# A change to a kernel

A Trainium2 kernel in Tile for eight cores. Each change is traced through the code before it is run; then its result is given, and at the end why.

## The inputs

From the reference program:

~~~python
D_MODEL = 1024
BATCH = 1
SEQ = 512
DEPTH = 1
HEAD_DIM = 64
N_MIX_HEADS = D_MODEL // HEAD_DIM
HEADS_PER_MIXER = N_MIX_HEADS // 4
GROUP_WIDTH = HEADS_PER_MIXER * HEAD_DIM
Q_BLOCK = 128
MOBA_BLOCK = 256
MOBA_TOPK = 3
MLA_Q_RANK = D_MODEL // 4
MLA_KV_RANK = D_MODEL // 8
MLA_NOPE = HEAD_DIM
MLA_ROPE = HEAD_DIM // 2
MLA_V = HEAD_DIM
ROPE_THETA = 10000.0
DILATED_BRANCHES = ((128, 1), (512, 4), (2048, 16))
SWA_WINDOW = 128
SWA_KV_HEADS = 2
SWA_KV_WIDTH = SWA_KV_HEADS * HEAD_DIM
D_FF = 4 * D_MODEL
EPS = 1e-6
NEG = -1e30
COL_WIDTHS = (GROUP_WIDTH, GROUP_WIDTH, GROUP_WIDTH,
              MLA_Q_RANK, MLA_KV_RANK, MLA_ROPE,
              GROUP_WIDTH, GROUP_WIDTH, GROUP_WIDTH,
              GROUP_WIDTH, SWA_KV_WIDTH, SWA_KV_WIDTH)
IN_COLS = sum(COL_WIDTHS)
kernel_name = "hybrid_parallel_moba_mla_dilated_swa"
_drawn_inputs = setup_float32
def setup_float32(seed: int = 0) -> dict:
    key = jax.random.key(0)
    ks = jax.random.split(key, 24)
    f = jnp.float32
    H = HEADS_PER_MIXER
    w = lambda k, shape, fan_in: jax.random.normal(k, shape, f) * (fan_in ** -0.5)
    g = lambda k, shape: 1.0 + 0.02 * jax.random.normal(k, shape, f)
    return {
        "x": jax.random.normal(ks[0], (BATCH, SEQ, D_MODEL), f),
        "attn_norm_g": g(ks[1], (DEPTH, D_MODEL)),
        "w_in": w(ks[2], (DEPTH, D_MODEL, IN_COLS), D_MODEL),
        "moba_q_g": g(ks[3], (DEPTH, HEAD_DIM)),
        "moba_k_g": g(ks[4], (DEPTH, HEAD_DIM)),
        "mla_qlat_g": g(ks[5], (DEPTH, MLA_Q_RANK)),
        "mla_kvlat_g": g(ks[6], (DEPTH, MLA_KV_RANK)),
        "mla_w_uq": w(ks[7], (DEPTH, MLA_Q_RANK, H * (MLA_NOPE + MLA_ROPE)), MLA_Q_RANK),
        "mla_w_ukv": w(ks[8], (DEPTH, MLA_KV_RANK, H * (MLA_NOPE + MLA_V)), MLA_KV_RANK),
        "mla_q_g": g(ks[9], (DEPTH, MLA_NOPE + MLA_ROPE)),
        "mla_k_g": g(ks[10], (DEPTH, MLA_NOPE + MLA_ROPE)),
        "dil_q_g": g(ks[11], (DEPTH, HEAD_DIM)),
        "dil_k_g": g(ks[12], (DEPTH, HEAD_DIM)),
        "swa_q_g": g(ks[13], (DEPTH, HEAD_DIM)),
        "swa_k_g": g(ks[14], (DEPTH, HEAD_DIM)),
        "swa_sinks": 0.5 * jax.random.normal(ks[15], (DEPTH, H), f),
        "group_out_g": g(ks[16], (DEPTH, 4, GROUP_WIDTH)),
        "w_o": w(ks[17], (DEPTH, D_MODEL, D_MODEL), D_MODEL),
        "mlp_norm_g": g(ks[18], (DEPTH, D_MODEL)),
        "w_up": w(ks[19], (DEPTH, D_MODEL, D_FF), D_MODEL),
        "w_down": w(ks[20], (DEPTH, D_FF, D_MODEL), D_FF),
    }
def setup_float32(seed=0):
    import zlib
    import numpy as np
    out = dict(_drawn_inputs(seed))
    spreads = {}
    factors = {'moba_q_g': 8.0,
     'moba_k_g': 8.0,
     'mla_qlat_g': 7.415,
     'mla_kvlat_g': 4.609,
     'mla_q_g': 6.94,
     'mla_k_g': 7.186,
     'dil_q_g': 8.0,
     'dil_k_g': 8.0,
     'swa_q_g': 8.0,
     'swa_k_g': 8.0,
     'swa_sinks': 8.0,
     'group_out_g': 3.773,
     'mlp_norm_g': 3.826}
    for name, (base, spread) in spreads.items():
        noise = np.random.default_rng([zlib.crc32(name.encode()), seed]).standard_normal(out[name].shape)
        drawn = base * np.exp(spread * noise) if base else spread * noise
        out[name] = __import__('jax').numpy.asarray(drawn.astype(out[name].dtype))
    for name, factor in factors.items():
        out[name] = (out[name] * factor).astype(out[name].dtype)
    return out
def setup_inputs():
    return {k: jnp.asarray(v).astype(jnp.bfloat16) for k, v in setup_float32(0).items()}
~~~

## The kernel

This version passes the check below.

~~~python
import numpy as np
import ml_dtypes
from contextlib import ExitStack
from concourse import mybir, bass
BF = mybir.dt.bfloat16
F16 = mybir.dt.float16
F32 = mybir.dt.float32
I32 = mybir.dt.int32
ACT = mybir.ActivationFunctionType
ALU = mybir.AluOpType
AXL = mybir.AxisListType
G8 = [list(range(8))]
EPS = 1e-6
NEG = -1e30
bf16 = ml_dtypes.bfloat16
def input_shard_spec():
    ab = ("core_a", "core_b")
    al = ("core_a", "core_b", "hbm")
    return {
        "mla_w_uq": (None, None, ab),
        "mla_w_ukv": (None, None, ab),
        "swa_sinks": (None, ab),
        "w_up": (None, None, al),
        "w_down": (None, al, None),
    }
def _consts():
    idx = np.arange(1, 13, dtype=np.float32).reshape(4, 3)
    slopes = np.exp2(-8.0 * idx / 12).astype(np.float32)
    i = np.arange(128)
    pos = np.arange(512).astype(np.float32)
    q, k = i[:, None], i[None, :]
    tri = np.where(k <= q, 0.0, NEG)
    prev = np.where(k > q, 0.0, NEG)
    dil = np.zeros((128, 512))
    for d in range(4):
        rel = q - k + d * 128
        c = ((rel <= 128) * 1 + (rel % 4 == 0) * 1 + (rel % 16 == 0) * 1) * (rel >= 0)
        dil[:, (3 - d) * 128:(4 - d) * 128] = np.where(c > 0, np.log(np.maximum(c, 1)), NEG)
    inv = 1.0 / (10000.0 ** (np.arange(0, 32, 2, dtype=np.float32) / 32))
    ang = pos[None, :] * inv[:, None]
    c, s = np.cos(ang), np.sin(ang)
    cs = np.concatenate([c, c, -s, s], 0).astype(np.float32)
    al = np.zeros((4, 9, 512), np.float32)
    ks = np.zeros((4, 6, 513), np.float32)
    qs = np.ones((4, 6, 512), np.float32)
    for h in range(4):
        for m in range(3):
            v = (slopes[h, m] * pos).astype(np.float32)
            for j in range(3):
                hi = v.astype(np.float16).astype(np.float32)
                al[h, m * 3 + j] = hi
                v = v - hi
        ks[h, 0:3, 0:512] = qs[h, 3:6] = al[h, 6:9]
        ks[h, 3:6, 512] = 1
    p = np.arange(128)
    g = (p[:, None] % 32 == p[None, :] % 32) * 1.0
    sel = np.zeros((128, 4, 64))
    for t in range(4):
        sel[p, t, t * 16 + p % 16] = 1
    dup = np.zeros((128, 128))
    for r in range(64):
        dup[64 + r, r % 32] = dup[64 + r, 32 + r % 32] = 1
    am = np.concatenate([prev, tri, dup[:, 0:64]], 1)
    bm = np.concatenate([tri, dil], 1)
    gl = np.concatenate([g, sel.reshape(128, 256)], 1)
    return (np.eye(128).astype(bf16), am.astype(bf16), bm.astype(bf16), gl.astype(bf16),
            cs, al[:, 0:6].astype(np.float16), ks.astype(np.float16), qs.astype(np.float16))
def kernel(tc, ins, outs):
    nc = tc.nc
    out = outs[0][0]
    id_d, am_d, bm_d, gl_d, cs_d, al_d, ks_d, qs_d = [
        nc.inline_tensor(a, name="kc%d" % i) for i, a in enumerate(_consts())]
    x = ins["x"][0]
    w_in = ins["w_in"][0].rearrange("(k p) c -> p k c", p=128)
    with ExitStack() as st_:
        st_.enter_context(tc.manual_schedule())
        sb = st_.enter_context(tc.sbuf_pool(name="sb", bufs=1))
        wk = st_.enter_context(tc.sbuf_pool(name="wk", bufs=2))
        ps = st_.enter_context(tc.psum_pool(name="ps", bufs=1))
        dma = nc.sync.dma_start
        pdma = nc.gpsimd.dma_start
        identt = sb.tile([128, 128], BF, name="ident")
        nc.scalar.dma_start(out=identt[:], in_=id_d[:, :])
        ident = identt[:]
        xb = sb.tile([128, 4, 1024], BF, name="xb")
        grA = sb.tile([8, 128], BF, name="grA")
        nc.scalar.dma_start(out=grA[:], in_=ins["attn_norm_g"][0].rearrange("(k p) -> k p", p=128))
        grK = sb.tile([3, 128], BF, name="grK")
        grR = sb.tile([3, 128], BF, name="grR")
        grM = sb.tile([2, 128], BF, name="grM")
        sk = sb.tile([65, 1], BF, name="sk")
        grL = sb.tile([16, 128], BF, name="grL")
        pdma(out=grK[0:1, :], in_=ins["mla_kvlat_g"][:, :])
        pdma(out=grK[1:3, :], in_=ins["mla_qlat_g"][0].rearrange("(k p) -> k p", p=128))
        pdma(out=grM[0:1, 0:96], in_=ins["mla_q_g"][:, :])
        pdma(out=grM[1:2, 0:96], in_=ins["mla_k_g"][:, :])
        for m, nm in enumerate(("moba", "dil", "swa")):
            pdma(out=grR[m:m + 1, 0:64], in_=ins[nm + "_q_g"][:, :])
            pdma(out=grR[m:m + 1, 64:128], in_=ins[nm + "_k_g"][:, :])
        wl = sb.tile([128, 8, 448], BF, name="wl")
        dma(out=wl[:, 0:4, 0:416], in_=w_in[:, 0:4, 768:1184])
        ones5 = sb.tile([128, 512], BF, name="ones")
        nc.vector.memset(ones5[:], 1.0)
        ones = ones5[:, 0:128]
        pid = nc.partition_id()
        h = pid // 2
        b = pid % 2
        xo = sb.tile([64, 1024], BF, name="xo")
        dma(out=xo[:], in_=x.rearrange("(t r a) c -> r t a c", t=4, r=8)[bass.ds(pid, 1)][0])
        dma(out=wl[:, 4:8, 0:416], in_=w_in[:, 4:8, 768:1184])
        for i in range(4):
            dma(out=xb[:, i, :], in_=x[i * 128:(i + 1) * 128, :])
        nc.scalar.preload_act_table_set("natural_log_exp_and_others")
        xsp = sb.tile([128, 8, 4, 32], BF, name="xsp")
        nc.gpsimd.memset(xsp[:], 0.0)
        onef = sb.tile([128, 1], F32, name="onef")
        nc.gpsimd.memset(onef[:], 1.0)
        epsc = sb.tile([128, 1], F32, name="epsc")
        nc.vector.memset(epsc[:], EPS)
        bd64 = sb.tile([128, 128], BF, name="bd64")
        nc.vector.memset(bd64[:], 0.0)
        nc.vector.memset(bd64[0:64, 0:64], 1 / 64)
        nc.vector.memset(bd64[64:128, 64:128], 1 / 64)
        ones96 = sb.tile([128, 128], BF, name="ones96")
        nc.vector.memset(ones96[:], 0.0)
        nc.vector.memset(ones96[0:96], 1.0)
        o96s = sb.tile([96, 128], BF, name="o96s")
        nc.vector.memset(o96s[:], 1 / 96)
        latSi = sb.tile([128, 4, 32], I32, name="latS")
        latS = latSi[:].bitcast(F16)
        nc.vector.memset(latSi[0:64, 3, :], 0)
        kT = [sb.tile([70, 513], F16, name="kT%d" % m) for m in range(2)]
        qT = [sb.tile([70, 512], F16, name="qT%d" % m) for m in range(2)]
        for m in range(2):
            nc.vector.memset(qT[m][64:67], 1.0)
        nc.vector.memset(kT[0][0:64, 512:513], 0.0)
        def gains(dst, n, *rows, tag="st", bufs=1):
            pg_ = ps.tile([128, 16], BF, name="pgf", tag=tag, bufs=bufs)
            o = 0
            for r, k in rows:
                nc.tensor.transpose(pg_[:, o:o + k], r, ident[0:k, 0:k])
                o += k
            nc.vector.tensor_copy(dst, pg_[:, 0:n])
        def dummies(n):
            pw = ps.tile([128, 512], F32, name="pw", tag="mm", bufs=3)
            for _ in range(n):
                nc.tensor.matmul(pw[:, 0:128], ones, ones, start=True, stop=True)
        gal = sb.tile([128, 11], F32, name="gal")
        def warm(n):
            pw = ps.tile([128, 512], F32, name="pw", tag="mm", bufs=3)
            for _ in range(n):
                nc.tensor.matmul(pw[:], ones, ones5[:], start=True, stop=True)
        ga, glt = gal[:, 0:8], gal[:, 8:11]
        xg = sb.tile([128, 8, 4, 128], F16, name="xg")
        rx = sb.tile([128, 4], F32, name="rx")
        def row_d3():
            d3s.clear()
            d3 = sb.tile([3, 512], BF, name="d3")
            nc.gpsimd.tensor_copy(d3[:].rearrange("p (t r a) -> p t r a", t=4, r=8), latAi[:].bitcast(BF)[0:3, :, 3, :].rearrange("p r (t a) -> p t r a", t=4))
            d3s.append(d3)
            return d3
        def row_rx(d3):
            prx = ps.tile([128, 4], F32, name="prx", tag="o", bufs=2)
            for i in range(4):
                nc.tensor.matmul(prx[:, i:i + 1], d3[:, i * 128:(i + 1) * 128], ones[0:3, 0:1], start=True, stop=True)
            lnx = sb.tile([128, 4], F32, name="lnx")
            nc.scalar.activation(lnx[:], prx[:], ACT.Ln)
            nc.scalar.activation(rx[:], lnx[:], ACT.Exp, scale=-0.5)
        e3 = sb.tile([3, 128], BF, name="e3")
        nc.vector.memset(e3[:], EPS)
        def x_T(i, tag="tp", bufs=2):
            tp = ps.tile([128, 8, 128], BF, name="tp", tag=tag, bufs=bufs)
            for k in range(8):
                nc.tensor.transpose(tp[:, k, :], xb[:, i, k * 128:(k + 1) * 128], ident)
            return tp
        def x_ev(i, tp, lo=0, hi=8):
            nc.vector.tensor_tensor(xg[:, lo:hi, i, :], tp[:, lo:hi, :], ga[:, lo:hi].unsqueeze(2).to_broadcast([128, hi - lo, 128]), ALU.mult)
        def x_ev_act(i, tp):
            for k in range(8):
                nc.scalar.activation(xg[:, k, i, :], tp[:, k, :], ACT.Copy, scale=ga[:, k:k + 1])
        xk = lambda k: xg[:, k].rearrange("p b c -> p (b c)")
        soi = sb.tile([128, 4, 66], I32, name="soi")
        so = soi[:].bitcast(BF)
        soq = soi[:].bitcast(F32)[:, :, 64:66]
        wo = sb.tile([128, 2, 4, 1024], BF, name="wo")
        wu = sb.tile([128, 8, 512], BF, name="wu")
        wd = sb.tile([128, 4, 1024], BF, name="wd")
        gls = sb.tile([128, 384], BF, name="gls")
        def late_loads():
            dma(out=gls[:], in_=gl_d[:, :])
            wod = ins["w_o"][0].rearrange("(m2 bb h d) c -> m2 bb d h c", m2=2, bb=2, h=4)
            for bb in range(2):
                for m2 in range(2):
                    dma(out=wo[m2 * 64:(m2 + 1) * 64, bb], in_=wod[m2, bb])
            dma(out=wu[:], in_=ins["w_up"][0].rearrange("(k p) c -> p k c", p=128))
            dma(out=wd[:], in_=ins["w_down"][0].rearrange("(k p) c -> p k c", p=128))
        def rsq(dst, src, bias=None):
            lnt = wk.tile([128, 512], F32, name="ln")
            ln = lnt[:, 0:src.shape[-1]]
            if bias is None:
                nc.scalar.activation(ln, src, ACT.Ln)
            else:
                nc.scalar.activation(ln, src, ACT.Ln, bias=bias)
            nc.scalar.activation(dst, ln, ACT.Exp, scale=-0.5)
        def qk_block(dst, w, i):
            for k in range(8):
                nc.tensor.matmul(dst, w[:, k, :], xg[:, k, i, :], start=(k == 0), stop=(k == 7))
        def qk_pass(w, gq, gk, qT, kT, pqk=None, split=False, tag="st", bufs=1):
            if pqk is None:
                pqk = ps.tile([128, 512], F32, name="pqk", tag="st", bufs=1)
                for i in range(4):
                    qk_block(pqk[:, i * 128:(i + 1) * 128], w, i)
                    if i < 3:
                        yield
            sqm = wk.tile([128, 512], BF, name="sq", tag="sq", bufs=3)
            nc.scalar.activation(sqm[:], pqk[:], ACT.Square)
            yield
            st = ps.tile([128, 512], F32, name="st", tag=tag, bufs=bufs)
            nc.tensor.matmul(st[:], e3[:], d3s[0][:], start=True, stop=False)
            nc.tensor.matmul(st[:], bd64[:], sqm[:], start=False, stop=True)
            ri = wk.tile([128, 512], F32, name="rinv", tag="rinv")
            ln = wk.tile([128, 512], F32, name="ln")
            nc.scalar.activation(ln[:], st[:], ACT.Ln)
            if split:
                yield
            nc.scalar.activation(ri[:], ln[:], ACT.Exp, scale=-0.5)
            yield
            nc.vector.scalar_tensor_tensor(kT[0:64, 0:512], pqk[64:128], gk, ri[64:128], ALU.mult, ALU.mult)
            yield
            nc.vector.scalar_tensor_tensor(qT[0:64], pqk[0:64], gq, ri[0:64], ALU.mult, ALU.mult)
            yield
        d3s = []
        def qk_half(hf, p2, gq, gk, qT, kT, tag="o", bufs=2):
            c = slice(hf * 256, hf * 256 + 256)
            sqm = wk.tile([128, 256], BF, name="sqh")
            nc.scalar.activation(sqm[:], p2, ACT.Square)
            yield
            st = ps.tile([128, 256], F32, name="sth", tag=tag, bufs=bufs)
            nc.tensor.matmul(st[:], e3[:], d3s[0][:, c], start=True, stop=False)
            nc.tensor.matmul(st[:], bd64[:], sqm[:], start=False, stop=True)
            ri = wk.tile([128, 512], F32, name="rinv", tag="rinv")
            rsq(ri[:, 0:256], st[:])
            yield
            nc.vector.scalar_tensor_tensor(kT[0:64, c], p2[64:128], gk, ri[64:128, 0:256], ALU.mult, ALU.mult)
            nc.vector.scalar_tensor_tensor(qT[0:64, c], p2[0:64], gq, ri[0:64, 0:256], ALU.mult, ALU.mult)
            yield
        def v_block(pv, wv, i):
            for k in range(8):
                nc.tensor.matmul(pv[:, i, :], xg[:, k, i, :], wv(k), start=(k == 0), stop=(k == 7))
        def v_rows(vt, wv, tag="o", bufs=2):
            pv = ps.tile([128, 4, 64], F32, name="pv", tag=tag, bufs=bufs)
            for i in range(4):
                v_block(pv, wv, i)
                yield
            v_ev(vt, pv)
            yield
        def v_ev(vt, pv):
            nc.vector.tensor_tensor(vt, pv[:], rx[:].unsqueeze(2).to_broadcast([128, 4, 64]), ALU.mult)
        def unit(m, t, qT, kT, vt, lo, mask, sink=False, rq=None):
            n = (t + 1 - lo) * 128
            e = n + sink
            S = ps.tile([128, 512], F32, name="S", tag="mm", bufs=3)
            qs = qT[:, t * 128:(t + 1) * 128]
            d = max(n - mask.shape[-1], 0)
            if d:
                nc.tensor.matmul(S[:, 0:d], qs, kT[:, lo * 128:lo * 128 + d], start=True, stop=True)
            nc.tensor.matmul(S[:, d:n], qs, kT[:, lo * 128 + d:(t + 1) * 128], start=True, stop=False)
            nc.tensor.matmul(S[:, d:n], ident, mask[:, mask.shape[-1] - (n - d):], start=False, stop=True)
            if sink:
                nc.tensor.matmul(S[:, n:e], qs, kT[:, 512:513], start=True, stop=True)
            yield
            nm = wk.tile([128, 1], F32, name="nm", bufs=4)
            nc.vector.tensor_reduce(nm[:], S[:, 0:e], AXL.X, ALU.max, negate=True)
            if rq is not None:
                nc.vector.tensor_tensor(nm[:], nm[:], rq[:, t:t + 1], ALU.mult)
            P = wk.tile([128, 512], BF, name="P", bufs=3)
            l = wk.tile([128, 1], F32, name="l", bufs=4)
            if rq is not None:
                nc.scalar.activation(P[:, 0:e], S[:, 0:e], ACT.Exp, bias=nm[:], scale=rq[:, t:t + 1], accum_out=l[:])
            else:
                nc.scalar.activation(P[:, 0:e], S[:, 0:e], ACT.Exp, bias=nm[:], accum_out=l[:])
            yield
            yield
            pt = ps.tile([128, 4, 128], BF, name="pt", tag="tp", bufs=2)
            nb = n // 128
            for j in range(nb):
                nc.tensor.transpose(pt[:, j, :], P[:, j * 128:(j + 1) * 128], ident)
            PT = wk.tile([128, 4, 128], BF, name="PT", bufs=3)
            nc.vector.tensor_copy(PT[:, 0:nb, :], pt[:, 0:nb, :])
            rl = wk.tile([128, 1], F32, name="rl", bufs=4)
            nc.vector.reciprocal(rl[:], l[:])
            yield
            po = ps.tile([128, 64], F32, name="po", tag="o", bufs=2)
            for j in range(nb):
                nc.tensor.matmul(po[:], PT[:, j, :], vt(lo + j), start=(j == 0), stop=(j == nb - 1))
            ov = so[:, t, m * 64:(m + 1) * 64]
            nc.scalar.activation(ov, po[:], ACT.Copy, scale=rl[:])
            yield
            j2 = wk.tile([128, 64], BF, name="j2")
            nc.vector.scalar_tensor_tensor(j2[:], ov, 1.0, ov, ALU.mult, ALU.mult, accum_out=soq[:, t, m:m + 1])
            yield
        def pipeline(units):
            live = []
            units = list(units)
            while units or live:
                if units:
                    for u in units.pop(0):
                        live.insert(0, u)
                for u in list(live):
                    if next(u, "end") == "end":
                        live.remove(u)
        def run(*seq):
            for g in seq:
                next(g)
        def role_a():
            wq = sb.tile([128, 8, 128], BF, name="wqA")
            dma(out=wq[:, :, 0:64], in_=w_in[:, :, bass.ds(h * 64 + 1952, 64)])
            dma(out=wq[:, :, 64:128], in_=w_in[:, :, bass.ds((h // 2) * 64 + 2208, 64)])
            wuq = sb.tile([128, 2, 128], BF, name="wuq")
            dma(out=wuq[:, :, 0:96], in_=ins["mla_w_uq"][0].rearrange("(k p) c -> p k c", p=128))
            wukv = sb.tile([128, 128], BF, name="wukv")
            dma(out=wukv[:], in_=ins["mla_w_ukv"][0])
            cs = sb.tile([128, 512], F32, name="cs")
            dma(out=cs[64:128], in_=cs_d[:, :])
            am = sb.tile([128, 320], BF, name="am")
            wv = sb.tile([128, 8, 64], BF, name="wvA")
            dma(out=am[:], in_=am_d[:, :])
            dma(out=kT[0][64:70, :], in_=ks_d[bass.ds(h, 1)][0])
            dma(out=qT[0][64:70, :], in_=qs_d[bass.ds(h, 1)][0])
            dma(out=sk[64:65, :], in_=ins["swa_sinks"][0:1, :])
            nc.gpsimd.memset(wv[0:1, 0, 0:1], 0.0)
            dma(out=wv[:], in_=w_in[:, :, bass.ds((h // 2) * 64 + 2336, 64)])
            tri, prevtri, dup = am[:, 128:256], am[:, 0:256], am[:, 256:320]
            nc.gpsimd.tensor_copy(wuq[:, :, 96:112], wuq[:, :, 80:96])
            nc.gpsimd.tensor_copy(wuq[:, :, 112:128], wuq[:, :, 64:80])
            nc.gpsimd.tensor_copy(kT[0][64:65, 512:513], sk[64:65, :])
            csg = sb.tile([128, 512], F32, name="csg")
            nc.vector.tensor_scalar(csg[64:128], cs[64:128], gr[64:128, 1:2], None, ALU.mult)
            lat = lambda c, lo=0, hi=128: latA[lo:hi, :, c, :].rearrange("p r (t a) -> p t r a", t=4)
            o4 = lambda ap: ap.rearrange("p (t r a) -> p t r a", t=4, r=8)
            kvn = sb.tile([128, 512], F16, name="kvn")
            sqk = wk.tile([128, 512], BF, name="sq", tag="sq", bufs=3)
            d3 = row_d3()
            nc.gpsimd.tensor_copy(o4(kvn[:]), lat(0))
            gate()
            late_loads()
            pn = ps.tile([128, 512], F32, name="pn", tag="mm", bufs=3)
            nc.tensor.matmul(o4(pn[0:64, :]), wukv[:, 0:64], lat(0), start=True, stop=True)
            nc.scalar.activation(sqk[0:64], pn[0:64], ACT.Square)
            pq = ps.tile([128, 512], F32, name="pq", tag="mm", bufs=3)
            for j in range(2):
                nc.tensor.matmul(o4(pq[:]), wuq[:, j, :], lat(1 + j), start=(j == 0), stop=(j == 1))
            sqq = wk.tile([128, 512], BF, name="sq", tag="sq", bufs=3)
            nc.scalar.activation(sqq[:], pq[:], ACT.Square, scale=float(96 ** -0.5))
            krc = sb.tile([128, 512], F16, name="krc")
            nc.vector.tensor_tensor(o4(sqk[64:96]), lat(3, 64, 96), lat(3, 64, 96), ALU.mult)
            nc.vector.tensor_tensor(o4(krc[64:128]), lat(3, 64), o4(csg[64:128]), ALU.mult)
            st = ps.tile([128, 512], F32, name="st", tag="mm", bufs=3)
            nc.tensor.matmul(st[:], o96s[0:96], sqk[0:96], start=True, stop=True)
            nc.tensor.matmul(pn[64:128, :], dup[64:128, :], krc[64:128], start=True, stop=True)
            rk = wk.tile([128, 512], F32, name="rinv", tag="rinv")
            rsq(rk[:], st[:], bias=epsc[:])
            prq = ps.tile([128, 4], F32, name="prq", tag="o", bufs=2)
            for i in range(4):
                nc.tensor.matmul(prq[:, i:i + 1], sqq[:, i * 128:(i + 1) * 128], ones96[:, 0:1], start=True, stop=True)
            lnq = sb.tile([128, 4], F32, name="lnq")
            nc.scalar.activation(lnq[:], prq[:], ACT.Ln, bias=epsc[:])
            rq = sb.tile([128, 4], F32, name="rq")
            nc.scalar.activation(rq[:], lnq[:], ACT.Exp, scale=-0.5)
            pvm = ps.tile([128, 4, 64], F32, name="pvm", tag="tp", bufs=2)
            for i in range(4):
                nc.tensor.matmul(pvm[:, i, :], kvn[:, i * 128:(i + 1) * 128], wukv[:, 64:128], start=True, stop=True)
            row_rx(d3)
            p2 = [ps.tile([128, 256], F32, name="pqs%d" % f, tag=g, bufs=n) for f, (g, n) in enumerate((("st", 1), ("o", 2)))]
            blk = lambda i: qk_block(p2[i // 2][:, (i % 2) * 128:(i % 2) * 128 + 128], wq, i)
            h0, h1 = [qk_half(f, p2[f][:], gs[0:64, 3:4], gr[64:128, 4:5], qT[0], kT[0], "tp", 2) for f in range(2)]
            blk(0)
            blk(1)
            vt = sb.tile([128, 4, 64], BF, name="vtA")
            vg = v_rows(vt[:], lambda k: wv[:, k], "st", 1)
            qTm = sb.tile([128, 512], F16, name="qTm")
            nc.vector.scalar_tensor_tensor(qTm[64:128], pq[64:128], gs[64:128, 0:1], cs[64:128], ALU.mult, ALU.mult)
            nc.vector.tensor_scalar(qTm[0:64], pq[0:64], gs[0:64, 0:1], None, ALU.mult)
            kTm = sb.tile([128, 512], F16, name="kTm")
            nc.vector.scalar_tensor_tensor(kTm[:], pn[:], gk1[:], rk[:], ALU.mult, ALU.mult)
            vm = sb.tile([128, 4, 64], BF, name="vm")
            us = [unit(0, t, qTm, kTm, lambda j: vm[:, j, :], 0, tri, rq=rq) for t in range(4)]
            us += [unit(1, t, qT[0], kT[0], lambda j: vt[:, j, :], max(t - 1, 0), prevtri, sink=True) for t in range(4)]
            u0, u1, u2, u3, u4 = us[0:5]
            run(h0, u0, u1)
            nc.vector.tensor_copy(vm[:], pvm[:])
            run(u0, h0, u2)
            blk(2)
            run(u1, u2, h0, u0, u0)
            blk(3)
            run(h1, u3, u1, u1, h1, u3, u4, vg, vg, u4, vg, vg, u2, u2, u0, h1, vg, u1, gl_gen())
            pipeline([[u0, u1, u2, u3, u4, us[5]], [us[6]], [us[7]]])
        def role_b():
            wq = [sb.tile([128, 8, 128], BF, name="wqB%d" % m) for m in range(2)]
            wv = sb.tile([128, 8, 2, 64], BF, name="wvB")
            bm = sb.tile([128, 640], BF, name="bm")
            dma(out=bm[:, 0:128], in_=bm_d[:, 0:128])
            for m, o in enumerate((0, 1184)):
                if m:
                    nc.gpsimd.memset(wq[1][0:1, 0, 0:1], 0.0)
                dma(out=wq[m][:, :, 0:64], in_=w_in[:, :, bass.ds(h * 64 + o, 64)])
                dma(out=wq[m][:, :, 64:128], in_=w_in[:, :, bass.ds(h * 64 + o + 256, 64)])
                dma(out=kT[m][64:67, 0:512], in_=al_d[bass.ds(h, 1)][0][m * 3:m * 3 + 3, :])
                dma(out=wv[:, :, m, :], in_=w_in[:, :, bass.ds(h * 64 + o + 512, 64)])
            dma(out=bm[:, 128:640], in_=bm_d[:, 128:640])
            vt = sb.tile([128, 2, 4, 64], BF, name="vtB")
            p2 = [ps.tile([128, 256], F32, name="pqh%d" % f, tag=g, bufs=n) for f, (g, n) in enumerate((("mm", 3), ("tp", 2)))]
            hq = [qk_half(f, p2[f][:], gs[0:64, 1:2], gr[64:128, 2:3], qT[0], kT[0]) for f in range(2)]
            qk1 = qk_pass(wq[1], gs[0:64, 2:3], gr[64:128, 3:4], qT[1][0:67], kT[1][0:67, 0:512], None, True, "mm", 3)
            blk = lambda i: qk_block(p2[i // 2][:, (i % 2) * 128:(i % 2) * 128 + 128], wq[0], i)
            blk(0)
            blk(1)
            blk(2)
            next(hq[0])
            d3 = row_d3()
            gate()
            late_loads()
            next(hq[0])
            blk(3)
            next(hq[1])
            next(hq[1])
            row_rx(d3)
            next(hq[0])
            v0 = v_rows(vt[:, 0], lambda k: wv[:, k, 0, :], "o", 2)
            v1 = v_rows(vt[:, 1], lambda k: wv[:, k, 1, :], "o", 2)
            us = [unit(m, t, qT[m][0:67], kT[m][0:67, 0:512], lambda j, m=m: vt[:, m, j, :], 0, bm[:, 0:128] if m == 0 else bm[:, 128:640])
                  for m in range(2) for t in range(4)]
            k = qk1
            u0, u1, u2, u3, u4, u5 = us[0:6]
            run(k, u0, u1, u0, hq[1], u1, k, u0, u0, k, u2, u2, u1, u1, k, u3, v0, v0, u3, k, v0, v0, k, v0, u2, u2, u0,
                k, u3, u3, k, u1, v1, v1, v1, v1, v1, u0, u1, u2, u4, u5, u4, u3, gl_gen())
            pipeline([[u2, u3, u4, u5, us[6]], [us[7]]])
        def gate():
            nc.gpsimd.tensor_copy(wo[0:1, 0, 0, 0:1], latA[0:1, 0, 0, 0:1])
            pdma(out=grL[0:8, :], in_=ins["mlp_norm_g"][0].rearrange("(k p) -> k p", p=128))
            gog = ins["group_out_g"][0].rearrange("(m2 bb) (h d) -> m2 bb h d", m2=2, h=4)
            for m2 in range(2):
                for bb in range(2):
                    pdma(out=grL[8 + bb * 4:12 + bb * 4, m2 * 64:(m2 + 1) * 64], in_=gog[m2, bb])
        r1i = sb.tile([128, 4, 66], I32, name="r1i")
        r1 = r1i[:].bitcast(BF)
        latAi = sb.tile([128, 8, 4, 32], I32, name="latA")
        latA = latAi[:].bitcast(F16)
        ev = [sb.tile([128, 8, 2, 64], BF, name="ev%d" % j) for j in range(4)]
        r3 = [sb.tile([128, 1024], BF, name="r3_%d" % t) for t in range(3)]
        r3h = [sb.tile([128, 512], BF, name="r3h%d" % t) for t in range(2)]
        fah = [sb.tile([128, 512], BF, name="fah%d" % t) for t in range(2)]
        fa = [sb.tile([128, 1024], BF, name="fa%d" % t) for t in range(3)]
        r2A = sb.tile([128, 4], F32, name="r2A")
        gl = sb.tile([128, 16], F32, name="gl")
        gsumf = sb.tile([128, 128], F32, name="gsumf")
        def gl_gen():
            gains(gl[:], 16, (grL[:], 16), tag="o", bufs=2)
            glb = sb.tile([128, 8], BF, name="glb")
            nc.gpsimd.tensor_scalar(gsumf[:], gls[:, 0:128], 1.0 / 256, None, ALU.mult)
            nc.gpsimd.tensor_copy(glb[:], gl[:, 0:8])
            for k in range(8):
                nc.gpsimd.tensor_tensor(wu[:, k, :], wu[:, k, :], glb[:, k:k + 1].to_broadcast([128, 512]), ALU.mult)
            yield
        with tc.collective(replica_groups=G8, shared_outs=[latAi[:], r1i[:]] + [e[:] for e in ev] + [r[:] for r in r3] + [r[:] for r in fa + r3h + fah] + [r2A[:]], sems=17) as cc:
            S_ = list(cc.sems)
            dummies(22)
            gains(gal[:], 11, (grA[:], 8), (grK[:], 3))
            pxo = ps.tile([128, 8, 64], BF, name="pxo", tag="tp", bufs=2)
            for k in range(8):
                nc.tensor.transpose(pxo[:, k, :], xo[:, k * 128:(k + 1) * 128], ident[0:64, 0:64])
            dummies(9)
            cpw = lambda kk: [nc.vector.tensor_copy(wl[:, kk * 4:kk * 4 + 4, o:o + 16], wl[:, kk * 4:kk * 4 + 4, i:i + 16]) for o, i in ((416, 400), (432, 384))]
            cpw(0)
            xgo = sb.tile([128, 8, 64], F16, name="xgo")
            xoT = sb.tile([128, 8, 64], BF, name="xoT")
            for k in (0, 4):
                nc.vector.tensor_tensor(xgo[:, k:k + 4], pxo[:, k:k + 4], ga[:, k:k + 4].unsqueeze(2).to_broadcast([128, 4, 64]), ALU.mult)
            junk = wk.tile([128, 1024], BF, name="junk")
            sso = sb.tile([64, 1], F32, name="sso")
            nc.scalar.activation(junk[0:64], xo[:], ACT.Square, accum_out=sso[:])
            lno = sb.tile([64, 1], F32, name="lno")
            nc.scalar.activation(lno[:], sso[:], ACT.Ln, bias=epsc[0:64], scale=1.0 / 1024)
            rxo = sb.tile([64, 3], F32, name="rxo")
            nc.scalar.activation(rxo[:, 2:3], lno[:], ACT.Exp, scale=-0.5)
            nc.scalar.activation(xoT[:].rearrange("p k c -> p (k c)"), pxo[:].rearrange("p k c -> p (k c)"), ACT.Copy)
            ms = sb.tile([64, 2], F32, name="ms")
            m3 = sb.tile([64, 3], BF, name="m3")
            nc.vector.tensor_scalar(ms[:, 0:1], sso[:], 1.0 / 1024, EPS, ALU.mult, ALU.add)
            nc.vector.tensor_copy(m3[:, 0:1], ms[:, 0:1])
            cpw(1)
            nc.vector.tensor_tensor(ms[:, 1:2], ms[:, 0:1], m3[:, 0:1], ALU.subtract)
            nc.vector.tensor_copy(m3[:, 1:2], ms[:, 1:2])
            for j in range(2):
                nc.vector.scalar_tensor_tensor(rxo[:, j:j + 1], rxo[:, 2:3], 1.0 / (128 << j), rxo[:, 2:3], ALU.mult, ALU.mult)
            nc.vector.tensor_tensor(m3[:, 2:3], ms[:, 1:2], m3[:, 1:2], ALU.subtract)
            dl = sb.tile([64, 3, 64], F16, name="dl")
            nc.vector.tensor_scalar(dl[:, 2, :], ident[0:64, 0:64], rxo[:, 2:3], None, ALU.mult)
            plat = ps.tile([64, 448], F32, name="plat", tag="mm", bufs=3)
            for k in range(8):
                nc.tensor.matmul(plat[:], xgo[:, k, :], wl[:, k, :], start=(k == 0), stop=(k == 7))
            tp0 = x_T(0)
            tp1 = x_T(1)
            latr = sb.tile([64, 448], F16, name="latr")
            nc.vector.tensor_copy(latr[:, 256:448], plat[:, 256:448])
            nc.vector.tensor_copy(latr[:, 0:256], plat[:, 0:256])
            ssl = sb.tile([64, 2], F32, name="ssl")
            jl = sb.tile([64, 384], BF, name="jl")
            nc.scalar.activation(jl[:, 256:384], latr[:, 256:384], ACT.Square, accum_out=ssl[:, 0:1])
            nc.vector.scalar_tensor_tensor(jl[:, 0:256], latr[:, 0:256], 1.0, latr[:, 0:256], ALU.mult, ALU.mult, accum_out=ssl[:, 1:2])
            lnl = sb.tile([64, 2], F32, name="lnl")
            for j in range(2):
                nc.scalar.activation(lnl[:, j:j + 1], ssl[:, j:j + 1], ACT.Ln, bias=epsc[0:64], scale=rxo[:, j:j + 1])
            rl_ = sb.tile([64, 2], F32, name="rl_")
            nc.scalar.activation(rl_[:], lnl[:], ACT.Exp, scale=-0.5)
            plt = ps.tile([128, 4, 64], F32, name="plt", tag="o", bufs=2)
            pl3 = ps.tile([128, 64], F32, name="pl3", tag="st", bufs=1)
            nc.tensor.matmul(pl3[0:3, :], m3[:], ident[0:64, 0:64], start=True, stop=True)
            nc.tensor.matmul(pl3[64:128, :], latr[:, 384:448], dl[:, 2, :], start=True, stop=True)
            nc.gpsimd.tensor_copy(grM[:, 96:112], grM[:, 80:96])
            nc.gpsimd.tensor_copy(grM[:, 112:128], grM[:, 64:80])
            gr = sb.tile([128, 5], F32, name="gr")
            nc.scalar.activation(latSi[:].bitcast(BF)[0:3, 3, :], pl3[0:3, :], ACT.Copy)
            nc.scalar.activation(latS[64:128, 3, :], pl3[64:128, :], ACT.Copy)
            dummies(4)
            for j in range(2):
                nc.vector.tensor_scalar(dl[:, j, :], ident[0:64, 0:64], rl_[:, j:j + 1], rxo[:, 2:3], ALU.mult, ALU.mult)
            nc.tensor.matmul(plt[:, 0, :], latr[:, 256:384], dl[:, 0, :], start=True, stop=True)
            for j in range(2):
                nc.tensor.matmul(plt[:, 1 + j, :], latr[:, j * 128:(j + 1) * 128], dl[:, 1, :], start=True, stop=True)
            nc.vector.tensor_tensor(latS[:, 0:3, :], plt[:, 0:3, :], glt.unsqueeze(2).to_broadcast([128, 3, 64]), ALU.mult)
            tp2 = x_T(2, "mm", 3)
            inc = cc.remote_dma_broadcast_einops(latAi[:].rearrange("p r k c -> p r (k c)"), latSi[:].rearrange("p k c -> p (k c)"), remote_sem=S_[8], repeat="R p f -> S p R f")
            cc.wait_inc(S_[8], inc, acquire=[latAi[:]])
            x_ev(0, tp0)
            gains(gr[:], 5, (grM[:], 2), (grR[:], 3))
            gs = sb.tile([128, 4], F32, name="gs")
            nc.gpsimd.tensor_scalar(gs[:, 0:1], gr[:, 0:1], float(96 ** -0.5), None, ALU.mult)
            nc.gpsimd.tensor_scalar(gs[0:64, 1:4], gr[0:64, 2:5], 0.125, None, ALU.mult)
            gk1 = sb.tile([128, 1], F32, name="gk1")
            nc.gpsimd.memset(gk1[64:128], 1.0)
            nc.gpsimd.tensor_copy(gk1[0:64], gr[0:64, 1:2])
            x_ev_act(2, tp2)
            dummies(8)
            tp3 = x_T(3)
            x_ev(1, tp1)
            x_ev(3, tp3)
            with tc.If(b == 1) as cmp:
                role_b()
            with cmp.Else():
                role_a()
            sel = gls[:, 128:144]
            inc = cc.remote_dma_broadcast_einops(r1i[:], soi[:], remote_sem=S_[0], rearrange="R (S a) t f -> S (R a) t f")
            cc.wait_inc(S_[0], inc, acquire=[r1i[:]])
            warm(6)
            pg = ps.tile([128, 8], F32, name="pg", tag="st", bufs=1)
            nc.tensor.matmul(pg[:].rearrange("p (t m) -> p t m", t=4), gsumf[:], r1i[:].bitcast(F32)[:, :, 64:66], start=True, stop=True)
            warm(2)
            lg = sb.tile([128, 8], F32, name="lg")
            nc.scalar.activation(lg[:], pg[:], ACT.Ln, bias=epsc[:])
            rg = sb.tile([128, 8], F32, name="rg")
            nc.scalar.activation(rg[:], lg[:], ACT.Exp, scale=-0.5)
            r1s = sb.tile([128, 4, 2, 64], BF, name="r1s")
            pot = ps.tile([128, 4, 128], BF, name="pot", tag="tp", bufs=2)
            for t in (0, 2):
                nc.vector.tensor_tensor(r1s[:, t:t + 2], r1[:, t:t + 2, 0:128].rearrange("p t (m d) -> p t m d", m=2), rg[:, t * 2:t * 2 + 4].rearrange("p (t m) -> p t m", t=2).unsqueeze(3).to_broadcast([128, 2, 2, 64]), ALU.mult)
            for t in range(4):
                nc.tensor.transpose(pot[:, t, :], r1s[:, t].rearrange("p m d -> p (m d)"), ident)
            oT = sb.tile([128, 2, 4, 64], BF, name="oT")
            for bb in range(2):
                nc.vector.tensor_tensor(
                    oT[:, bb].rearrange("p h (t a) -> p t h a", t=4),
                    pot[:].rearrange("p t (h b a) -> p b t h a", h=4, b=2)[:, 1 - bb],
                    gl[:, 8 + bb * 4:12 + bb * 4].unsqueeze(1).unsqueeze(3).to_broadcast([128, 4, 4, 16]), ALU.mult)
            warm(2)
            xs = [sb.tile([128, 2, 64], BF, name="xs%d" % j) for j in range(4)]
            sqx = sb.tile([128, 8, 64], BF, name="sqx")
            for j in range(4):
                py = ps.tile([128, 2, 64], F32, name="py%d" % j, tag="mm", bufs=3)
                for bb in range(2):
                    for f in range(2):
                        for hh in range(4):
                            nc.tensor.matmul(py[:, f, :], wo[:, bb, hh, (j * 2 + f) * 128:(j * 2 + f + 1) * 128], oT[:, bb, hh], start=(bb + f + hh == 0), stop=(bb + f + hh == 5))
                fs = slice(j * 2, j * 2 + 2)
                nc.vector.tensor_tensor(xs[j][:], py[:], xoT[:, fs, :], ALU.add)
                s_ = S_[(1, 2, 15, 16)[j]]
                inc = cc.remote_dma_broadcast_einops(ev[j][:].rearrange("p r k c -> p r (k c)"), xs[j][:].rearrange("p k c -> p (k c)"), remote_sem=s_, repeat="R p f -> S p R f")
                cc.wait_inc(s_, inc, acquire=[ev[j][:]])
                nc.scalar.activation(sqx[:, fs, :].rearrange("p k c -> p (k c)"), xs[j][:].rearrange("p k c -> p (k c)"), ACT.Square)
            for j in range(4):
                nc.gpsimd.tensor_copy(xsp[:, j * 2:j * 2 + 2, :, 0:16], xs[j][:].rearrange("p k (t a) -> p k t a", t=4))
            sqs = sb.tile([128, 64], F32, name="sqs")
            nc.vector.tensor_reduce(sqs[:], sqx[:].rearrange("p k c -> p c k"), AXL.X, ALU.add)
            def own_r2():
                pss = ps.tile([16, 4], F32, name="pss", tag="st", bufs=1)
                for t in range(4):
                    nc.tensor.matmul(pss[:, t:t + 1], sqs[:, t * 16:(t + 1) * 16], onef[:], start=True, stop=True)
                r2 = sb.tile([16, 4], F32, name="r2")
                nc.vector.tensor_scalar(r2[:], pss[:], 1.0 / 1024, EPS, ALU.mult, ALU.add)
                nc.vector.reciprocal(r2[:], r2[:])
                inc = cc.remote_dma_broadcast_einops(r2A[:], r2[:], remote_sem=S_[12], repeat="R a t -> S (R a) t")
                cc.wait_inc(S_[12], inc, acquire=[r2A[:]])
            uT = sb.tile([128, 4, 512], BF, name="uT")
            tags = (("mm", 3), ("mm", 3), ("o", 2), ("o", 2))
            pus = [ps.tile([128, 512], F32, name="pu%d" % f, tag=tags[f][0], bufs=tags[f][1]) for f in range(4)]
            pf = [ps.tile([128, 512], F32, name="pf%d" % f, tag="tp", bufs=2) for f in range(2)]
            for kk in range(4):
                if kk == 2:
                    own_r2()
                    for k in range(8):
                        nc.tensor.matmul(pf[k // 4][:, (k % 4) * 128:(k % 4 + 1) * 128], xsp[:, k].rearrange("p t a -> p (t a)"), ident, start=(k % 4 == 0), stop=False)
                for f in range(4):
                    for k in range(kk * 2, kk * 2 + 2):
                        nc.tensor.matmul(pus[f][:].rearrange("p (r c) -> p r c", r=8), wu[:, k, f * 128:(f + 1) * 128], ev[kk][:, :, k % 2, :], start=(k == 0), stop=(k == 7))
            for f in range(4):
                ur = wk.tile([128, 512], BF, name="ur")
                nc.scalar.activation(ur[:].rearrange("p (t r a) -> p t r a", t=4, r=8), pus[f][:].rearrange("p (r t a) -> p t r a", r=8, t=4), ACT.Relu)
                nc.vector.tensor_tensor(uT[:, f, :], ur[:], ur[:], ALU.mult)
            def down(t, hfs, fs):
                for f in fs:
                    for hf in hfs:
                        nc.tensor.matmul(pds[t][hf][:], uT[:, f, t * 128:(t + 1) * 128], wd[:, f, hf * 512:(hf + 1) * 512], start=(f == 0), stop=(f == 3))
            def new_pd(t):
                pds[t] = [ps.tile([128, 512], F32, name="pd", tag=g, bufs=n) for g, n in ((("mm", 3), ("mm", 3)), (("mm", 3), ("st", 1)), (("o", 2), ("o", 2)), (("mm", 3), ("mm", 3), ("st", 1)))[t]]
                parts[t] = wk.tile([128, 1024], BF, name="part", bufs=4)
            def send0(t):
                nc.vector.tensor_scalar(parts[t][:, 0:512], pds[t][0][:], r2A[:, t:t + 1], None, ALU.mult)
            def send_half(hf):
                part = parts[3]
                if hf == 0:
                    send0(3)
                else:
                    nc.vector.tensor_scalar(part[:, 512:768], pds[3][1][:, 0:256], r2A[:, 3:4], None, ALU.mult)
                    nc.scalar.activation(part[:, 768:1024], pds[3][2][:, 0:256], ACT.Copy, scale=r2A[:, 3:4])
                s_ = S_[(6, 13)[hf]]
                inc = cc.remote_dma_broadcast_einops(r3h[hf][:], part[:, hf * 512:(hf + 1) * 512], remote_sem=s_, rearrange="R (S a) c -> S (R a) c")
                cc.wait_inc(s_, inc, acquire=[r3h[hf][:]])
            def total_half(hf):
                fo = wk.tile([16, 512], BF, name="foh")
                nc.tensor.matmul(pf[hf][96:112, :], sel, r3h[hf][:], start=False, stop=True)
                if hf == 0:
                    nc.vector.tensor_copy(fo[:], pf[hf][96:112, :])
                else:
                    nc.scalar.activation(fo[:], pf[hf][96:112, :], ACT.Copy)
                s_ = S_[(11, 14)[hf]]
                inc = cc.remote_dma_broadcast_einops(fah[hf][:], fo[:], remote_sem=s_, repeat="R a c -> S (R a) c")
                cc.wait_inc(s_, inc, acquire=[fah[hf][:]])
            def send(t):
                part = parts[t]
                nc.scalar.activation(part[:, 512:1024], pds[t][1][:], ACT.Copy, scale=r2A[:, t:t + 1])
                inc = cc.remote_dma_broadcast_einops(r3[t][:], part[:], remote_sem=S_[3 + t], rearrange="R (S a) c -> S (R a) c")
                cc.wait_inc(S_[3 + t], inc, acquire=[r3[t][:]])
            def total(t):
                fo = wk.tile([16, 1024], BF, name="fo", bufs=4)
                rows = slice(t * 32, t * 32 + 16)
                for hf in range(2):
                    nc.tensor.matmul(pf[hf][rows, :], sel, r3[t][:, hf * 512:(hf + 1) * 512], start=False, stop=True)
                nc.vector.tensor_copy(fo[:, 0:512], pf[0][rows, :])
                nc.scalar.activation(fo[:, 512:1024], pf[1][rows, :], ACT.Copy)
                s_ = S_[(7, 9, 10, 11)[t]]
                inc = cc.remote_dma_broadcast_einops(fa[t][:], fo[:], remote_sem=s_, repeat="R a c -> S (R a) c")
                cc.wait_inc(s_, inc, acquire=[fa[t][:]])
            pds, parts = {}, {}
            new_pd(0)
            down(0, (0, 1), (0, 1, 2, 3))
            send0(0)
            send(0)
            new_pd(1)
            down(1, (0,), range(4))
            send0(1)
            down(1, (1,), range(4))
            send(1)
            new_pd(2)
            down(2, (0,), range(4))
            send0(2)
            total(0)
            down(2, (1,), range(4))
            send(2)
            new_pd(3)
            down(3, (0,), range(4))
            send_half(0)
            total(1)
            for q in range(2):
                for f in range(4):
                    nc.tensor.matmul(pds[3][1 + q][:, 0:256], uT[:, f, 384:512], wd[:, f, 512 + q * 256:768 + q * 256], start=(f == 0), stop=(f == 3))
            send_half(1)
            total(2)
            total_half(0)
            total_half(1)
            for t in range(3):
                dma(out=out[t * 128:(t + 1) * 128, :], in_=fa[t][:])
            for hf in range(2):
                dma(out=out[384:512, hf * 512:(hf + 1) * 512], in_=fah[hf][:])
~~~

## The check

Each version is built for the chip and then run in the instruction-level simulator with its race detector on. The run must end, and the outputs must be finite and agree with the reference within bounds. A version can fail by a data race, a semaphore race, a deadlock, NaN or inf, wrong values, a read of memory that it has not written, or a refusal by the build. The simulator fills memory that was never written with NaN and refuses most reads of bytes that still belong to an earlier tile. Tile gives a tile its slot at its first write; tiles of one tag take their slots in the order in which the code first writes them, while other ready work may be reordered; a deadlock over slots is found when the kernel is built.

## Change 1, to the kernel above

~~~diff
--- before.py
+++ after.py
@@ -141,8 +141,8 @@
                 nc.tensor.transpose(pg_[:, o:o + k], r, ident[0:k, 0:k])
                 o += k
             nc.vector.tensor_copy(dst, pg_[:, 0:n])
-        def dummies(n):
-            pw = ps.tile([128, 512], F32, name="pw", tag="mm", bufs=3)
+        def dummies(n, tag="mm", bufs=3):
+            pw = ps.tile([128, 512], F32, name="pw", tag=tag, bufs=bufs)
             for _ in range(n):
                 nc.tensor.matmul(pw[:, 0:128], ones, ones, start=True, stop=True)
         gal = sb.tile([128, 11], F32, name="gal")
@@ -334,8 +334,6 @@
             nc.gpsimd.tensor_copy(wuq[:, :, 96:112], wuq[:, :, 80:96])
             nc.gpsimd.tensor_copy(wuq[:, :, 112:128], wuq[:, :, 64:80])
             nc.gpsimd.tensor_copy(kT[0][64:65, 512:513], sk[64:65, :])
-            csg = sb.tile([128, 512], F32, name="csg")
-            nc.vector.tensor_scalar(csg[64:128], cs[64:128], gr[64:128, 1:2], None, ALU.mult)
             lat = lambda c, lo=0, hi=128: latA[lo:hi, :, c, :].rearrange("p r (t a) -> p t r a", t=4)
             o4 = lambda ap: ap.rearrange("p (t r a) -> p t r a", t=4, r=8)
             kvn = sb.tile([128, 512], F16, name="kvn")
@@ -346,6 +344,7 @@
             late_loads()
             pn = ps.tile([128, 512], F32, name="pn", tag="mm", bufs=3)
             nc.tensor.matmul(o4(pn[0:64, :]), wukv[:, 0:64], lat(0), start=True, stop=True)
+            nc.scalar.activation(o4(sqk[64:96]), lat(3, 64, 96), ACT.Square)
             nc.scalar.activation(sqk[0:64], pn[0:64], ACT.Square)
             pq = ps.tile([128, 512], F32, name="pq", tag="mm", bufs=3)
             for j in range(2):
@@ -353,11 +352,12 @@
             sqq = wk.tile([128, 512], BF, name="sq", tag="sq", bufs=3)
             nc.scalar.activation(sqq[:], pq[:], ACT.Square, scale=float(96 ** -0.5))
             krc = sb.tile([128, 512], F16, name="krc")
-            nc.vector.tensor_tensor(o4(sqk[64:96]), lat(3, 64, 96), lat(3, 64, 96), ALU.mult)
-            nc.vector.tensor_tensor(o4(krc[64:128]), lat(3, 64), o4(csg[64:128]), ALU.mult)
+            nc.vector.scalar_tensor_tensor(o4(krc[64:128]), lat(3, 64), gr[64:128, 1:2], o4(cs[64:128]), ALU.mult, ALU.mult)
+            dummies(4, "o", 2)
             st = ps.tile([128, 512], F32, name="st", tag="mm", bufs=3)
             nc.tensor.matmul(st[:], o96s[0:96], sqk[0:96], start=True, stop=True)
             nc.tensor.matmul(pn[64:128, :], dup[64:128, :], krc[64:128], start=True, stop=True)
+            dummies(6, "o", 2)
             rk = wk.tile([128, 512], F32, name="rinv", tag="rinv")
             rsq(rk[:], st[:], bias=epsc[:])
             prq = ps.tile([128, 4], F32, name="prq", tag="o", bufs=2)
@@ -433,7 +433,7 @@
             k = qk1
             u0, u1, u2, u3, u4, u5 = us[0:6]
             run(k, u0, u1, u0, hq[1], u1, k, u0, u0, k, u2, u2, u1, u1, k, u3, v0, v0, u3, k, v0, v0, k, v0, u2, u2, u0,
-                k, u3, u3, k, u1, v1, v1, v1, v1, v1, u0, u1, u2, u4, u5, u4, u3, gl_gen())
+                k, k, u3, u3, u1, v1, v1, v1, v1, u4, u5, v1, u4, u2, u0, u1, u3, gl_gen())
             pipeline([[u2, u3, u4, u5, us[6]], [us[7]]])
         def gate():
             nc.gpsimd.tensor_copy(wo[0:1, 0, 0, 0:1], latA[0:1, 0, 0, 0:1])
~~~

### Trace

1. The diff, hunk by hunk.
   - `dummies` gains `tag` and `bufs`, with defaults equal to the old values.
   - `csg` and the `tensor_scalar` that filled it are removed.
   - An ACT Square now writes `sqk[64:96]` from `lat(3, 64, 96)`, ahead of the Square of `pn[0:64]`.
   - Two DVE `tensor_tensor` lines go. One `scalar_tensor_tensor` takes over, writing `krc[64:128]` from latA, `gr` and `cs`.
   - `dummies(4, "o", 2)` and `dummies(6, "o", 2)` are added around the `st` and `dup` matmuls (tag `o`, 2 banks).
   - The second line of `run` in role_b is permuted.

2. Do the trip counts in role_b still fit? `run` uses a bare `next(g)`, so one step too many would raise.
   - `qk_pass` with `split=True` yields 3 + 1 + 1 + 1 + 1 + 1 = 8 times. The first line holds six `k` and the new second line two, so 8.
   - `unit` yields 6 times. u0 has 5 on the first line plus 1, so 6. u1 has 4 plus 2, so 6.
   - u2 has 4 plus 1 and takes its sixth in `pipeline`. u3 has 2 plus 2 plus 1 and does the same.
   - u4 has 2 and u5 has 1. v1 has 4 plus 1, so 5, which equals the yields of `v_rows`.
   - No generator is overrun.

3. Are operands ready at their new places in role_b? u4's first step reads `qT[1]` and `kT[1]`. Their writers are the seventh and eighth `k`, now the two leading ones, so they come earlier still. `vt[:, 1]` is written by `v_ev` in the fifth v1, and u4 reads it only at its fifth step, in `pipeline`. Both reads follow their writes.

4. Can the new order knot the slots?
   - Tag `mm` (3): S tiles of u0, u1, u2, u3, then `st` of `qk_pass`, then u4, u5. u4's and u5's S need S tiles whose last reader, the `Exp` of step 2, was already written on the first line. `st` is read by `ACT.Ln` in the same k step.
   - Tag `o` (2): u1's `po`, then `pv` of v1, then u2's `po`. `pv` is freed by `v_ev`; between its first write and that read stand only u4 and u5, which use `mm`.
   - `P` (3): u0, u1, u2, u3, u4 take slots 0, 1, 2, 0, 1. u4's `P` waits for u1's transposes, u1's fourth step, on the first line.
   - `PT` (3): u3 takes u0's slot, and u0's fifth step closes the first line. `l` and `nm` (4): u4 takes u0's, already read.
   - Every wait points to a line written earlier, so no cycle forms.

5. Can the new `pw` tiles in tag `o` block? Before role_a the tag holds `plt`, read by the `tensor_tensor` into `latS`. Then come pw (4 matmuls), pw (6), `prq`, `prx`, `p2[1]`. Over two slots that is A, B, A, B, A in some labelling. Each pw has no reader and is freed by its own matmuls, which sit earlier on PE; `p2[1]` waits for the `ACT.Ln` of `prq`, as before. The tile is 512 × 4 = 2048 bytes, one bank, and the tags stay at 3 + 2 + 2 + 1 = 8 banks. `ones` is set near the top. No deadlock and no growth.

6. Is the new ACT Square sound? It reads `latA[64:96, :, 3, :]`, whose source is `latS[64:128, 3, :]`, written by ACT before the broadcast. `cc.wait_inc(S_[8], inc, acquire=[latAi[:]])` declares the acquisition before the branch, and Tile's tracking extends to an ACT reader. Input and output both start at partition 64. The pattern has dims t, r, a; the `Relu` into `ur` already gives ACT dims of that count. `sqk[0:64]` and `sqk[64:96]` are disjoint, and the `st` matmul depends on both. The values are the same squares in bf16.

7. Are the bytes of the new DVE line written? `gr[64:128, 1:2]` comes from `gains(gr[:], 5, ...)`, `cs[64:128]` from its DMA, and latA as above. The SBUF inputs all start in quadrant 2, so the Trainium skill's held-and-hang rule for unlike quadrants is not met. The product order changes from k·(cs·g) to (k·g)·cs, in fp32 internally, before rounding to F16. That is negligible. `csg` has no other reader in the printed code.

8. Is that line's shape legal? `lat(3, 64)` is `p r (t a) -> p t r a`. Steps in F16 elements are t 16 (count 4), r 256 (count 8) and a 1 (count 16). Neither t,r nor r,a merges: 256 × 8 is not 16, and 1 × 16 is not 256. The input therefore keeps three free dims.
   - The removed `tensor_tensor` had that shape. The Trainium skill's page on DVE scalar operands gives that layout as three 3-D patterns and says it has no immediates.
   - Every other `scalar_tensor_tensor` in the kernel has one free dim, among them `kT[0:64, 0:512]`, `qT[0:64]`, `qTm`, `kTm`, `j2`, `jl`, `rxo`. They do not show that three are allowed.

9. Does such an instruction fit? The Trainium skill's overview says an instruction has 64 bytes, and its SBUF page describes an operand as one start address plus step and count pairs with a 16-bit step. Taking a 4-byte address and 16-bit counts, a 3-D pattern is 4 + 3 × 4 = 16 bytes, and three are 48. The remaining 16 must hold opcode, semaphore fields, dtypes, channel count and operation. `scalar_tensor_tensor` adds a second operation and a scalar field, 4 bytes for an address or an fp32 immediate. That is consistent with the `tensor_tensor` layout having no immediate, and it points to fewer dims for the scalar form. The Trainium skill does not give that layout's limit outright, so this remains an inference, though a tight one.

10. Weighing. The role_b reorder, the dummies and the ACT Square all close. What remains is the `scalar_tensor_tensor` with an input of three unmergeable free dims, on an instruction whose encoding appears to lack the room. If refused, that happens at the build, ahead of any simulated fault. If accepted, no later fault was found: its bytes are written and its quadrants agree. The forecast leans to a refusal by the build, with passing as the main alternative.

Verdict before the run: the build refuses it (chance of passing: 42 in 100).

### Result

The version was refused by the build.

~~~text
AssertionError: scalar_tensor_tensor: in0 lowers to [[2048, 64], [16, 4], [256, 8], [1, 16]], which has 3 free dimensions of more than one element; the compiler back end takes at most two besides the partition dimension (contiguous dimensions merge: slice or rearrange the operand so that they do, or issue one scalar_tensor_tensor per outer index) (the compiler back end: "ScalarTensorTensor instruction requires 2D or 3D inputs")
~~~

## Trying a fix

Steps 8 to 10 found this fault: in0 is `lat(3, 64)`, whose [16, 4], [256, 8], [1, 16] are t, r and a, three free dimensions where two are allowed. One instruction per t leaves two, still without `csg`.

~~~diff
--- before.py
+++ after.py
@@ -353,5 +353,6 @@
             nc.scalar.activation(sqq[:], pq[:], ACT.Square, scale=float(96 ** -0.5))
             krc = sb.tile([128, 512], F16, name="krc")
-            nc.vector.scalar_tensor_tensor(o4(krc[64:128]), lat(3, 64), gr[64:128, 1:2], o4(cs[64:128]), ALU.mult, ALU.mult)
+            for t in range(4):
+                nc.vector.scalar_tensor_tensor(o4(krc[64:128])[:, t], lat(3, 64)[:, t], gr[64:128, 1:2], o4(cs[64:128])[:, t], ALU.mult, ALU.mult)
             dummies(4, "o", 2)
             st = ps.tile([128, 512], F32, name="st", tag="mm", bufs=3)
~~~

Each instruction now has in0 as [256, 8], [1, 16], and the `cs` and `krc` slices are 128 contiguous elements. The four slices cover all of `krc[64:128]` before the `dup` matmul reads it, and no tile is added. The other `scalar_tensor_tensor` lines have one free dimension. A fault the refusal hid, in the reordered `run` or the `pw` tiles of tag `o`, is the remaining risk; their counts and slots close on paper. Chance of passing: 88 in 100.

The patched version passed the check.

The run confirms that `scalar_tensor_tensor` takes these operands once t is outside the view, and that no later fault shows in the reordered `run`, the `pw` tiles or the ACT Square under this check; the patched version was not run on a chip. The patch cures the fault for the check. It gives up the single DVE instruction, now four, and keeps `csg` removed. No other printed `scalar_tensor_tensor` needs mending.

## Why change 1 failed

The rule comes from the message: a `scalar_tensor_tensor` input may keep at most two free dimensions of more than one element besides the partition, counted after contiguous ones merge. Before the change the same view of `latA` was read by `nc.vector.tensor_tensor`, which accepted it in the passing kernel, and the gain had its own `tensor_scalar` on contiguous operands. Fusing the two multiplies moved the view to the stricter instruction.

On a chip. The build refuses this version, so no program exists and nothing reaches a chip.

The trace in hindsight. The forecast was right, and step 8 decided it: it found the three free dims that do not merge, and declined to take the other `scalar_tensor_tensor` lines as evidence that three are allowed.

Step 3 is false in part: "now the two leading ones, so they come earlier still". The seventh `k`, which writes `kT[1]`, already led that line; only the eighth, which writes `qT[1]`, moved forward. The ordering conclusion stands.

Step 9 rested on a guess at field sizes; the result settles the limit at two free dims without confirming that layout. The patched version keeps the `run` order, the added `dummies` and the ACT Square, so the conclusions of steps 2 to 6 agree with that run.

To carry over. When a `tensor_tensor` and a per-partition scale are fused into one `scalar_tensor_tensor`, lower each input to steps and counts, merge what is contiguous, and check that at most two free dims of more than one element remain; acceptance of the same view by `tensor_tensor` does not carry over.
